# A change to a kernel

A Trainium2 kernel in raw Bass. Each change is traced through the code before it is run; then its result is given, and at the end why.

## The inputs

From the reference program:

~~~python
D_MODEL = 1024
BATCH = 1
SEQ = 512
DEPTH = 2
CHUNK = 64
Q_BLOCK = 128
MLA_HEADS = 8
MLA_NOPE = 64
MLA_ROPE = 32
MLA_V = 64
Q_LORA = 384
KV_LORA = 256
ROPE_THETA = 10000.0
FOX_HEADS = 8
FOX_HEAD_DIM = 64
CONV_CHANNELS = 512
CONV_WIDTH = 31
FFN_HIDDEN = -(-8 * D_MODEL // (3 * 256)) * 256
N_BRANCHES = 3
RMS_EPS = 1e-6
LN_EPS = 1e-5
IN_SIZES = (
    Q_LORA,
    KV_LORA,
    MLA_ROPE,
    FOX_HEADS * FOX_HEAD_DIM,
    FOX_HEADS * FOX_HEAD_DIM,
    FOX_HEADS * FOX_HEAD_DIM,
    FOX_HEADS,
    2 * CONV_CHANNELS,
    N_BRANCHES * D_MODEL,
)
IN_WIDTH = int(sum(IN_SIZES))
IN_SPLITS = [int(v) for v in np.cumsum(IN_SIZES)[:-1]]
kernel_name = "hybrid_mla_fox_conformer_gated"
~~~

The reference program's inputs, by name, type and shape:

~~~text
x: float32 [1, 512, 1024]
positions: int32 [1, 512]
norm_mix_g: float32 [2, 1024]
w_in: float32 [2, 1024, 6312]
b_gate: float32 [2, 3072]
q_norm_g: float32 [2, 384]
w_uq: float32 [2, 384, 768]
kv_norm_g: float32 [2, 256]
w_ukv: float32 [2, 256, 1024]
b_forget: float32 [2, 8]
dw_kernel: float32 [2, 31, 512]
dw_bias: float32 [2, 512]
conv_ln_g: float32 [2, 512]
conv_ln_b: float32 [2, 512]
w_bo_a: float32 [2, 512, 1024]
w_bo_b: float32 [2, 512, 1024]
w_bo_c: float32 [2, 512, 1024]
w_out: float32 [2, 1024, 1024]
norm_ffn_g: float32 [2, 1024]
w_ffn_gate: float32 [2, 1024, 2816]
w_ffn_up: float32 [2, 1024, 2816]
w_ffn_down: float32 [2, 2816, 1024]
final_norm_g: float32 [1024]
~~~

## The kernel

This version passes the check below. Parts that the changes do not touch are left out, as marked.

~~~python
from contextlib import ExitStack, contextmanager
import numpy as np
import concourse.bass as bass
from concourse import mybir
F32 = mybir.dt.float32
F32R = mybir.dt.float32r
BF16 = mybir.dt.bfloat16
I32 = mybir.dt.int32
ALU = mybir.AluOpType
ACT = mybir.ActivationFunctionType
AX_X = mybir.AxisListType.X
P = 128
DEPTH, D, T = 2, 1024, 512
DT = D // P
TT = T // P
Q_LORA, KV_LORA = 384, 256
NOPE, ROPE, VDIM, HEADS = 64, 32, 64, 8
PAIRS = HEADS // 2
CONV, TAPS = 512, 31
CT = CONV // P
FFN = 2816
FT = FFN // P
THETA = 10000.0
RMS_EPS, LN_EPS = 1e-6, 1e-5
MLA_SCALE = (NOPE + ROPE) ** -0.5
FOX_SCALE = NOPE ** -0.5
CHUNK_MASK = 64
MASKED = -1e30
C_Q = 0
C_KV = C_Q + Q_LORA
C_KR = C_KV + KV_LORA
C_QB = C_KR + ROPE
C_KB = C_QB + HEADS * NOPE
C_VB = C_KB + HEADS * NOPE
C_F = C_VB + HEADS * NOPE
C_CONV = C_F + HEADS
C_GATE = C_CONV + 2 * CONV
IN_WIDTH = C_GATE + 3 * D
PARAMS = (("norm_mix_g", 8), ("norm_ffn_g", 8), ("b_gate", 24), ("q_norm_g", 3), ("kv_norm_g", 2), ("dw_bias", 4),
          ("conv_ln_g", 4), ("conv_ln_b", 4))
R_MIX, R_FFN, R_BG, R_Q, R_KV, R_DWB, R_LNG, R_LNB = (sum(n for _, n in PARAMS[:i]) for i in range(8))
ROWS = sum(n for _, n in PARAMS)
G_ROWS = [DEPTH * sum(n for _, n in PARAMS[:i]) + (DT if i else 0) for i in range(8)]
PARAM_ROWS = DEPTH * ROWS + DT
MISC = ROPE + HEADS
CONV_CH, LAT_CH, UP_CH, QKV_CH, MERGE_CH, OUT_CH, FFN_CH, DOWN_CH = 8, 8, 8, 12, 48, 8, 44, 24
CHUNKS = CONV_CH + LAT_CH + UP_CH + QKV_CH + MERGE_CH + OUT_CH + FFN_CH + DOWN_CH
TILES = 8 + 6 + 14 + 12 + 48 + 8 + 44 + 8
EVENTS = 8 + 8 + 15 + 12 + 48 + 8 + 44 + 24
EVACS = TILES - 10
UP_COPIES = 10
BANKS = 4
SCORE_BANKS = 3
STEPS = 2 * HEADS * TT
RAW, SPLIT = 4, 2
DOWN_K = (8, 8, 6)
RAW_CREDIT, EVAC_CREDIT, EXP_CREDIT, TURN_CREDIT, O_CREDIT, STD_CREDIT = RAW, BANKS, SCORE_BANKS, 2, 1, 1
CONV_TAPS = (0, 0, 1, 1, 2, 2, 1, 0)
UP_TAPS = (0, 0, 1, 1, 0, 3, 1, 1)
LN_TURNS = 3
PASS2_TURNS = D // P // 2
CENTRE = ((), (0, 1), (2, 3), ())
SWISH = ((), (0, 1), (2, 3), ())
OC_LOW = ((), (0,), (1, 2), (3,))
FEED = ("v0", "q0", "k0", "v1", "q1", "k1", "v2", "q2", "k2", "v3", "q3", "k3", "g0", "g1", "g2", "g3", "g4", "g5")
FEED_STEPS = (4, 3, 3, 4, 3, 4, 3, 4, 3, 3, 4, 3, 4, 3, 4, 3, 4, 3)
FEED_END = [sum(FEED_STEPS[:n + 1]) - 1 for n in range(len(FEED))]
FEED_UNITS = [u for n in FEED_STEPS for u in {3: (3, 3, 2), 4: (2, 2, 2, 2)}[n]] + [3, 3]
GATES_AHEAD = 3
V_TURN_STEPS = {12: 0, 20: 1, 28: 2, 36: 3}
PASS1 = [(3, c) for c in range(4)] + [(j, c) for j in range(GATES_AHEAD) for c in (2, 3)] + [(j, c) for j in range(4, 8) for c in range(4)]
PASS1_TAPS = [3, 3, 2, 2] + [1] * 5 + [2, 5, 3, 1, 0]
STEP_TAPS = [1 + (g % 3 == 1) for g in range(62)] + [1, 1]
TAP_LIST = [(0, k) for k in range(sum(CONV_TAPS) + sum(UP_TAPS))]
# ... lines 75 to 77 left out
P_AT = (0, P, 3 * P, 6 * P)
FOX_ORDER = ((0, 0, 0), (1, 0, P), (0, 3, 2 * P), (1, 3, 6 * P), (0, 1, 0), (1, 1, 2 * P), (0, 2, 4 * P), (1, 2, 7 * P))
CUM_ROWS = 32 + HEADS
CUM_HI = ROPE
P_T_STEP = 3 * P
P_T_SIZE = 3 * P_T_STEP + T
CHUNK_LIST = (
# ... lines 85 to 95 left out
RING_COUNTS = [16 * sum(c[3] for c in CHUNK_LIST[i::RAW]) for i in range(RAW)]
SQUARES, FEEDS = 5 + CT + 2 * DT, 5 + CT + DT + DT + FT + DT
LAT_AT = {2: (0, 1), 3: (2,), 4: (3, 4)}
LAST = (len(PASS1) + 16 + 8 + FFN // P * 2 + 8) % BANKS
UP_TILES = (1, 1, 2, 2, 2, 2, 0, TT)
UP_EVENTS = (1, 1, 2, 2, 2, 2, 1, TT)
HALVES = [(i + ROPE // 2) % ROPE for i in range(ROPE)]
MISC_AT = [16 * sum(c[3] for c in CHUNK_LIST[i % RAW:i + 1:RAW]) for i in (6, 7)]
LAT, CONVS, UP, QKV, MERGE, MERGE2, OUT, FF, DOWN = 0, 8, 16, 24, 36, 68, 84, 92, 136
X_BLOCKS = 4
WARM = (8, 4)
X_TILES = DT // X_BLOCKS
X_COPIES = (4, 5, 3, 2, 6, 7)
X_EARLY = 2
OWN = 1 + 1 + 4 + 2 + STEPS + DT + 1 + FT
TWO_PI = 2 * np.pi
ROUND = 1.5 * 2.0 ** 23
PI_PARTS = (6.28125, 4058 / 2.0 ** 21, 3.0199160e-7)
PI_DOWN = 3.1415925
def split_views(kind, size, to, of):
    return [(to[:, 0:size], of[:, 0:size])]
def step_of(g):
    pair, s = g // 8, g % 8
    return (pair, s // 4, s % 4, P_AT[s % 4]) if pair < PAIRS else (pair, *FOX_ORDER[s])
def score_slot(g):
    return (g + 2) % SCORE_BANKS
def tile_of(t, j):
    return t[:, bass.ds(j, 1), :].rearrange("p a t -> p (a t)")
class Count:
    def __init__(self, start=0):
        self.n, self.dyn = start, 0
    def add(self, by=1):
        self.n += by
        return self.value
    @property
    def value(self):
        return self.dyn + self.n
@contextmanager
def repeat(eng, times, per):
    with eng.Fori(0, times) as i:
        old = [(c, c.n, c.dyn) for c, _ in per]
        for c, by in per:
            if by:
                c.dyn = c.dyn + i * by
        yield i
        for (c, by), (_, n, _) in zip(per, old):
            assert c.n - n == by, f"a turn adds {c.n - n}, not {by} ({[k for k, (q, _) in enumerate(per) if q is c]})"
        for (c, by), (_, n, dyn) in zip(per, old):
            c.n, c.dyn = n + by * times, dyn
def layers(per):
    for l in range(DEPTH):
        old = [c.n for c, _ in per]
        yield l
        for (c, by), n in zip(per, old):
            assert l == DEPTH - 1 or c.n - n == by, f"a layer adds {c.n - n}, not {by}"
def trunk(nc, dram, out):
    KB = 1024
    base = nc.sbuf_base + (-nc.sbuf_base) % 64
    free = [base]
    def at(name, off, shape, dt=F32):
        return nc.alloc_sbuf_tensor_at(name, shape, dt, offset=off)
    def sb(name, shape, dt=F32):
        size = int(np.prod(shape[1:])) * (2 if dt == BF16 else 4)
        t = at(name, free[0], shape, dt)
        free[0] += size + (-size) % 32
        assert free[0] <= nc.sbuf_usable_end, (name, free[0] - nc.sbuf_usable_end)
        return t
# ... lines 163 to 174 left out
    tmp = [sb(f"tmp{i}", [P, T]) for i in range(4)]
    u_off = free[0]
    u_pad = sb("u_pad", [P, CT, TAPS - 1 + T])
    out_g = [at(f"out_g{i}", u_off + 2 * i * KB, [P, T]) for i in range(4)]
    c_off = free[0]
    c_acc = sb("c_acc", [P, CT, T])
    ones = sb("ones", [P, P])
    ident = sb("ident", [P, P])
    ident_b = sb("ident_b", [P, P], BF16)
    mask_b = sb("mask_b", [P, P], BF16)
    params = sb("params", [P, PARAM_ROWS])
    par = sb("par", [P, ROWS + DT])
    dwk = sb("dwk", [P, CT, DEPTH * TAPS])
    dwk_l = sb("dwk_l", [P, CT, TAPS])
    b_f = sb("b_f", [P, DEPTH])
    exp_sink = sb("exp_sink", [P, 1])
# ... lines 191 to 197 left out
    cum_x = sb("cum_x", [P, T], F32R)
# ... lines 199 to 209 left out
    p_b = at("p_b", r0 + 72 * KB, [P, 10 * P])
# ... lines 211 to 232 left out
    x_diag = x_acc
# ... lines 234 to 249 left out
    x_rows = at("x_rows", r0, [P, TT, D])
    out_rows = at("out_rows", r0, [P, TT, D])
    par_rows = at("par_rows", r0 + 16 * KB, [P, P])
    dw_rows = at("dw_rows", r0 + 17 * KB, [P, CONV])
    const_sb = at("const_sb", r0 + 20 * KB, [P, 3 * P + 2])
# ... lines 255 to 257 left out
    with ExitStack() as ctx:
        bank = [ctx.enter_context(nc.psum_tensor(f"bank{i}", [P, 512], F32)) for i in range(8)]
        s_bank, t_bank, o_bank, stat_bank = bank[0:4], bank[4:6], bank[6], bank[7]
        feed_bank = (stat_bank, s_bank[SCORE_BANKS])
        x_bank = (t_bank[0], t_bank[1], o_bank, stat_bank, s_bank[2], s_bank[3], t_bank[0], t_bank[1])
        def sem(name):
            return ctx.enter_context(nc.semaphore(name))
# ... lines 265 to 290 left out
        cum_zero = sem("cum_zero")
# ... lines 292 to 332 left out
        const_ok = sem("const_ok")
        par_turned = sem("par_turned")
# ... lines 335 to 345 left out
        def passed(eng):
            eng.sem_inc(wait_held, 1)
        block = ctx.enter_context(nc.Block())
        @block.sync
        def _(sp):
            n = [0]
            freed = Count()
            def load(*parts):
                slot = n[0] % RAW
                sp.wait_ge(lo_done, freed.add())
                passed(sp)
                for to, src in parts:
                    sp.dma_start(to(raw[slot]), src).then_inc(raw_ready[slot], 16)
                n[0] += 1
            def block_of(w, row, k_tiles, col):
                src = w[bass.ds(row, k_tiles * P), bass.ds(col, P)].rearrange("(k p) c -> p k c", p=P)
                load((lambda r: r[:, 0:k_tiles * P].rearrange("p (k c) -> p k c", k=k_tiles), src))
            w_in, w_out, w_gate, w_up, w_down = (dram[k] for k in ("w_in", "w_out", "w_ffn_gate", "w_ffn_up", "w_ffn_down"))
            w_bo = [dram[k] for k in ("w_bo_a", "w_bo_b", "w_bo_c")]
            def x_block(i):
                cols = slice(i * X_TILES * P, (i + 1) * X_TILES * P)
                sp.dma_start(x_rows[:, :, cols], dram["x"][:, cols].rearrange("(t p) c -> p t c", p=P)).then_inc(in_x[i], 16)
            for l in layers([(freed, CHUNKS)]):
# ... lines 369 to 376 left out
                if l == 0:
                    for which in (6, 7):
                        (name, rows), at_row = PARAMS[which], G_ROWS[which]
                        sp.dma_start(par_rows[at_row:at_row + DEPTH * rows, :],
                                     dram[name].rearrange("l (r c) -> (l r) c", c=P)).then_inc(in_par, 16)
                    sp.dma_start(par_rows[DEPTH * DT:(DEPTH + 1) * DT, :], dram["final_norm_g"].rearrange("(r c) -> r c", c=P)).then_inc(in_par, 16)
                    sp.dma_start(dw_rows[0:DEPTH * TAPS, :], dram["dw_kernel"]).then_inc(in_dw, 16)
                    sp.dma_start(pos_i[:], dram["positions"].broadcast_to([P, T])).then_inc(in_pos, 16)
                    with nc.allow_non_contiguous_dma("16 biases"):
                        sp.dma_start(b_f[ROPE:MISC, :], dram["b_forget"].rearrange("l h -> h l")).then_inc(in_bf, 16)
# ... lines 387 to 398 left out
                def heads_of(w, row, k_tiles, width, col, cols, b):
                    parts = []
                    for k in range(k_tiles):
                        src = w[bass.ds(row + k * P, P), 4 * b * width:(4 * b + 4) * width].rearrange("p (h c) -> p h c", c=width)
                        to = lambda r, k=k: r[:, 4 * cols * k:4 * cols * (k + 1)].rearrange("p (h c) -> p h c", h=4)
                        parts.append((to, src[:, :, col:col + cols]))
                    load(*parts)
# ... lines 406 to 444 left out
        def _(pool):
# ... lines 446 to 448 left out
            def clear(acc):
                nc.gpsimd.memset(acc[:], 0.0).then_inc(acc_zero, 1)
                pool.wait_ge(acc_zero, zero.add())
            def first_square():
                pool.wait_ge(sq_ready, sq.add())
                pool.sem_inc(sq_added, 1)
                pool.wait_ge(sq_added, sq.value)
            def add_square(acc, ring, i):
                pool.wait_ge(sq_ready, sq.add())
                nc.gpsimd.tensor_tensor(acc[:], acc[:], ring[i % 2][:], ALU.add).then_inc(sq_added, 1)
                pool.wait_ge(sq_added, sq.value)
            def pair_low(pair):
                hi_out, lo_out = (oa_hi, ob_hi)[pair // PAIRS], (oa_lo, ob_lo)[pair // PAIRS]
                pool.wait_ge(o_hi_done, ohi.add())
                nc.gpsimd.tensor_tensor(lo_out[:, pair % PAIRS, :], o_raw[:], hi_out[:, pair % PAIRS, :].bitcast(F32),
                                        ALU.subtract).then_inc(o_lo_done, 1)
                pool.wait_ge(o_lo_done, ol.add())
                passed(pool)
            for s, credit in ((lo_done, RAW_CREDIT), (evac_done, EVAC_CREDIT), (exp_done, EXP_CREDIT),
                              (turn_out, TURN_CREDIT), (o_hi_done, O_CREDIT), (o_lo_done, O_CREDIT), (std_ready, STD_CREDIT),
                              (sq_ready, DT), (sq_added, DT)):
                pool.sem_inc(s, credit)
            nc.gpsimd.memset(ones[:], 1.0).then_inc(zero_ok, 1)
            nc.gpsimd.memset(eps_t[:, 0:1], RMS_EPS).then_inc(zero_ok, 1)
            nc.gpsimd.memset(eps_t[:, 1:2], LN_EPS).then_inc(zero_ok, 1)
            nc.gpsimd.memset(eps_t[:, 2:3], RMS_EPS / MLA_SCALE ** 2).then_inc(zero_ok, 1)
            nc.gpsimd.memset(u_pad[:, :, 0:TAPS - 1], 0.0).then_inc(zero_ok, 1)
            for l in layers([(sq, SQUARES), (zero, 2), (stat, 6), (pv, HEADS),
                                      (evac, EVACS), (fed, FEEDS), (ohi, HEADS), (ol, HEADS), (own, 2), (fz, 1), (rt, 2)]):
# ... lines 478 to 485 left out
                F = slice(ROPE, MISC)
                evac.add(6)
                pool.wait_ge(misc_ready, l + 1)
                passed(pool)
                nc.gpsimd.tensor_scalar(key_a[F, :], misc_t[F, :], b_l[F, :], 0.0, ALU.add, ALU.min).then_inc(forget_m, 1)
                nc.gpsimd.tensor_scalar(misc_t[F, :], misc_t[F, :], b_l[F, :], None, ALU.add).then_inc(pool_own, 1)
                pool.wait_ge(forget_m, fz.add())
                passed(pool)
                nc.gpsimd.tensor_scalar(f_sum[F, :], key_a[F, :], 2.0, None, ALU.mult).then_inc(pool_own, 1)
                pool.wait_ge(pool_own, own.add(2))
                nc.gpsimd.tensor_tensor(f_sum[F, :], f_sum[F, :], misc_t[F, :], ALU.subtract).then_inc(forget_z, 1)
                pool.wait_ge(forget_z, fz.value)
                M = slice(NOPE + ROPE, NOPE + ROPE + TT)
                if l == 0:
                    pool.wait_ge(trig, 2)
                    pool.wait_ge(const_ok, 3)
                nc.gpsimd.memset(q_t[M, :, :], 0.0).then_inc(mask_zero, 1)
                nc.gpsimd.memset(k_t[M, :, :], 0.0).then_inc(mask_zero, 1)
                pool.wait_ge(mask_zero, 2 * (l + 1))
                half = ones[M, 0:CHUNK_MASK].unsqueeze(1).broadcast_to([TT, HEADS, CHUNK_MASK])
                for b in range(TT):
                    mine = ident[M, NOPE + ROPE + b:NOPE + ROPE + b + 1]
                    first, second = b * P, b * P + CHUNK_MASK
                    nc.gpsimd.tensor_scalar(q_t[M, :, first:first + CHUNK_MASK], half, mine, None, ALU.mult).then_inc(mask_put, 1)
                    nc.gpsimd.tensor_scalar(k_t[M, :, second:second + CHUNK_MASK], half, mine, MASKED, ALU.mult, ALU.mult).then_inc(mask_put, 1)
                pool.wait_ge(mask_put, 2 * TT * (l + 1))
                if l == 0:
                    nc.gpsimd.tensor_scalar(cum_x[:], ident[:].unsqueeze(1).broadcast_to([P, TT, P]), 0.0, None, ALU.mult).then_inc(cum_zero, 1)
                    pool.wait_ge(cum_zero, 1)
                    nc.gpsimd.memset(head_col[:], 0.0).then_inc(cum_zero, 1)
                    pool.wait_ge(cum_zero, 2)
                    for n in range(4):
                        first = 32 * n + n // 2
                        nc.gpsimd.tensor_copy(head_col[32 * n:32 * n + HEADS, :],
                                              ident[32 * n:32 * n + HEADS, first:first + HEADS:2]).then_inc(cum_zero, 1)
                        pool.wait_ge(cum_zero, 3 + n)
                evac.add(CONV_CH + 2)
                for g in range(HEADS):
                    if g % 4 == 0:
                        pool.wait_ge(rope_turned, rt.add())
                    rows = slice(ROPE * (g % 4), ROPE * (g % 4 + 1))
# ... lines 527 to 557 left out
        def _(act):
# ... lines 559 to 562 left out
            def split(i):
                size, kind, _, dmas = CHUNK_LIST[i % CHUNKS]
                slot = i % RAW
                act.wait_ge(raw_ready[slot], rr[slot].add(16 * dmas))
                act.wait_ge(mm_done, ev.add(CHUNK_LIST[(i - 2) % CHUNKS][2]))
                last = None
                for to, of in split_views(kind, size, w_hi[i % SPLIT], raw[slot]):
                    last = nc.scalar.copy(to, of)
                last.then_inc(hi_done, 1)
            def feed(src, gain, hi, sq, i, first=False):
                nc.scalar.activation(hi, src, ACT.Copy, scale=gain).then_inc(feed_hi, 1)
                if not first:
                    act.wait_ge(sq_added, sqa.value - 1)
                    passed(act)
                sqa.add()
                nc.scalar.activation(sq[i % 2][:], src, ACT.Square).then_inc(sq_ready, 1)
            def root(std, size, eps, scale=1.0):
                act.wait_ge(stat_done, stat.add())
                nc.scalar.activation(std[:], stat_bank[:], ACT.Sqrt, scale=1.0 / (size * scale ** 2),
                                     bias=eps_t[:, eps:eps + 1]).then_inc(std_ready, 1)
            def row_squares(first, last):
                for t in range(first, last):
                    nc.scalar.activation(row_sq[:, t, :], x_rows[:, t, :], ACT.Square, accum_out=row_sum[:, t:t + 1]).then_inc(row_done, 1)
            def first_root():
                row_squares(2, TT)
                act.wait_ge(row_done, TT)
                nc.scalar.activation(std_col[:], row_sum[:], ACT.Sqrt, scale=1.0 / D, bias=eps_t[:, 0:1]).then_inc(col_std, 1)
            def first_rstd():
                act.wait_ge(stat_done, stat.add())
                nc.scalar.copy(rstd_x[:], stat_bank[:]).then_inc(std_ready, 1)
            def first_tables():
                act.wait_ge(par_turned, 2)
                nc.scalar.copy(params[:, DEPTH * DT:PARAM_ROWS], o_bank[:, DEPTH * DT:PARAM_ROWS])
                nc.scalar.copy(dwk[:], o_bank[:, P:P + CT * DEPTH * TAPS].rearrange("p (c k) -> p c k", c=CT)).then_inc(par_ok, 1)
            def angle_tables():
                act.wait_ge(angles, 2)
                nc.scalar.activation(cos_t[:], tmp[2][:], ACT.Sin).then_inc(trig, 1)
                nc.scalar.activation(sin_t[:], tmp[3][:], ACT.Sin, scale=const_sb[:, 3 * P + 1:3 * P + 2]).then_inc(trig, 1)
            def exp_table():
                nc.scalar.activation(exp_sink[:], eps_t[:, 0:1], ACT.Exp)
            def attention(l):
                F = slice(ROPE, MISC)
                def turn(g):
                    act.wait_ge(turn_done, tn.add())
                    if g % 8 == 0:
                        if g:
                            act.wait_ge(pv_done, pv.value)
                        pv.add()
                    _, e, q, _ = step_of(g)
                    to = p_t[e][:, q * P:q * P + (q + 1) * P_T_STEP].rearrange("p (k c) -> p k c", c=P_T_STEP)[:, :, 0:P]
                    nc.scalar.copy(to, t_bank[g % 2][:, 0:(q + 1) * P].rearrange("p (k q) -> p k q", q=P)).then_inc(turn_out, 1)
                def pair_out(pair):
                    hi_out = (oa_hi, ob_hi)[pair // PAIRS]
                    act.wait_ge(pv_done, ohi.add())
                    act.wait_ge(o_lo_done, olo.value)
                    olo.add()
                    nc.scalar.copy(o_raw[:], o_bank[:])
                    nc.scalar.copy(hi_out[:, pair % PAIRS, :], o_bank[:]).then_inc(o_hi_done, 1)
                for g in range(STEPS):
                    pair, s = g // 8, g % 8
# ... lines 623 to 636 left out
                    if g in (9, 10):
                        e = g - 9
                        act.wait_ge(cum_ready, l + 1)
                        nc.scalar.copy(cum_x[64 * e + CUM_HI:64 * e + CUM_HI + HEADS, :], f_sum[F, :]).then_inc(cum_hi, 1)
                    if g == 13:
                        nc.scalar.copy(head_of[:], head_col[:].unsqueeze(2).broadcast_to([P, PAIRS, P])).then_inc(cum_put, 1)
                    if g == 17:
                        act.wait_ge(cum_low, l + 1)
                        nc.scalar.copy(cum_x[96 - CUM_HI:96 - CUM_HI + HEADS, :], cum_x[32 - CUM_HI:32 - CUM_HI + HEADS, :].bitcast(F32)).then_inc(cum_put, 1)
                    if g - 2 in V_TURN_STEPS:
                        act.wait_ge(vt_done, vt.add())
# ... lines 648 to 663 left out
            def first_split(c):
                act.wait_ge(raw_ready[c], rr[c].add(16))
                nc.scalar.copy(w_hi[c][:], raw[c][:]).then_inc(hi_done, 1)
# ... lines 667 to 796 left out
                def pass2(i, turn=0):
                    for c in range(4):
                        split(MERGE2 + 4 * turn + c + 2)
                        evac.add()
                        e = c // 2
                        if c % 2 == 0:
                            act.wait_ge(evac_done, evac.value)
                            nc.scalar.activation(gate[e][:], tmp[e][:], ACT.Sigmoid,
                                                 bias=par[:, bass.ds(i * 2 + (R_BG + 2 * DT + e), 1)]).then_inc(sig_done, 1)
                        else:
                            act.wait_ge(y_ready, yr.add())
                            nc.scalar.copy(tile_of(y_hi, i * 2 + e), y_sum[e][:]).then_inc(feed_hi, 1)
# ... lines 809 to 817 left out
                def hidden(i, first=False):
                    for c in range(4):
                        split(FF + c + 2)
                        if first and c == 0:
                            root(x_std, D, 0)
                        evac.add()
                        if c % 2 == 0:
                            act.wait_ge(evac_done, evac.value)
                            nc.scalar.activation(tmp[1][:], tmp[0][:], ACT.Sigmoid).then_inc(sig_done, 1)
                        else:
                            act.wait_ge(ff_ready, fr.add())
                            nc.scalar.copy(tile_of(f_hi, i * 2 + c // 2), tmp[2][:]).then_inc(feed_hi, 1)
# ... lines 830 to 853 left out
            act.wait_ge(out_turned, DT)
            act.wait_ge(rstd_ready, 5 * DEPTH + 1)
            for t in range(TT):
                nc.scalar.activation(out_rows[:, t, T:2 * T], bank[TT + t][:], ACT.Copy, scale=rstd_col[:, t:t + 1]).then_inc(out_copied, 1)
        @block.vector
        def _(dve):
# ... lines 860 to 862 left out
            ex.n = EXP_CREDIT
            def mine(ins):
                ins.then_inc(dve_own, 1)
                dve.wait_ge(dve_own, own.add())
            def mine_later(ins):
                ins.then_inc(dve_own, 1)
                own.add()
            def mine_now():
                dve.wait_ge(dve_own, own.value)
            def split(i):
                size, kind = CHUNK_LIST[i % CHUNKS][:2]
                dve.wait_ge(hi_done, hi.add())
                h, last = w_hi[i % SPLIT], None
                for (to, of), (part, _) in zip(split_views(kind, size, w_lo[i % SPLIT], raw[i % RAW]),
                                               split_views(kind, size, h, raw[i % RAW])):
                    last = nc.vector.tensor_tensor(to, of, part.bitcast(F32), ALU.subtract)
                last.then_inc(lo_done, 1)
            def misc_weights(l, part):
                i = LAT + 6 + part
                dve.wait_ge(raw_ready[i % RAW], l * RING_COUNTS[i % RAW] + MISC_AT[part])
                of = raw[i % RAW][:, 0:4 * MISC].rearrange("p (k c) -> p k c", k=4)
                to = misc_w[i % SPLIT][:].rearrange("p (k c) -> p k c", k=4)
                by = params[:, l * DT + 4 * part:l * DT + 4 * part + 4].unsqueeze(2).broadcast_to([P, 4, MISC])
                nc.vector.tensor_tensor(to, of, by, ALU.mult).then_inc(lo_done, 1)
            tiles = [0]
            def tile_ready():
                dve.wait_ge(mm_done, mm.add())
                tiles[0] += 1
                return (tiles[0] - 1) % BANKS
            def evacuated(ins):
                ins.then_inc(evac_done, 1)
                out_n.add()
            def evacuated_here():
                dve.wait_ge(evac_done, out_n.value)
            def scaled(to, b, by, rows=slice(0, P), scale=None):
                if scale is None:
                    return nc.vector.tensor_tensor(to, s_bank[b][rows, :], by[rows, :], ALU.mult)
                return nc.vector.scalar_tensor_tensor(to, s_bank[b][rows, :], scale, by[rows, :], ALU.mult, ALU.mult)
            def feed_low(src, gain, h, lo):
                dve.wait_ge(feed_hi, fh.add())
                if gain is None:
                    ins = nc.vector.tensor_tensor(lo, src, h.bitcast(F32), ALU.subtract)
                else:
                    ins = nc.vector.scalar_tensor_tensor(lo, src, gain, h.bitcast(F32), ALU.mult, ALU.subtract)
                ins.then_inc(feed_lo, 1)
            def factor(root_t, to):
                dve.wait_ge(std_ready, std.add())
                nc.vector.reciprocal(to[:], root_t[:]).then_inc(rstd_ready, 1)
                dve.wait_ge(rstd_ready, rst.add())
                passed(dve)
            def part_of_factor(n, root_t, to):
                if n == 0:
                    dve.wait_ge(std_ready, std.add())
                part = slice(n * P, (n + 1) * P)
                ins = nc.vector.reciprocal(to[:, part], root_t[:, part])
                if n == 3:
                    ins.then_inc(rstd_ready, 1)
                    dve.wait_ge(rstd_ready, rst.add())
            last_tile = [None]
            def tap(c, k):
                if taps.n % (CT * TAPS):
                    dve.wait_ge(tap_done, taps.value - (last_tile[0] not in (None, c)))
                last_tile[0] = c
                if k == 0:
                    ins = nc.vector.tensor_scalar(c_acc[:, c, :], u_pad[:, c, 0:T], dwk_l[:, c, 0:1],
                                                  par[:, R_DWB + c:R_DWB + c + 1], ALU.mult, ALU.add)
                else:
                    ins = nc.vector.scalar_tensor_tensor(c_acc[:, c, :], u_pad[:, c, k:k + T], dwk_l[:, c, k:k + 1],
                                                         c_acc[:, c, :], ALU.mult, ALU.add)
                ins.then_inc(tap_done, 1)
                taps.add()
            def attention():
                def normalise(g):
                    n = g % 4
                    _, _, q, p_at = step_of(g)
                    dve.wait_ge(exp_done, ex.add())
                    mine(nc.vector.reciprocal(row_inv[:, n:n + 1], row_sum[:, n:n + 1]))
                    p = p_b[:, p_at:p_at + (q + 1) * P]
                    nc.vector.tensor_scalar(p, p, row_inv[:, n:n + 1], None, ALU.mult).then_inc(norm_done, 1)
# ... lines 942 to 955 left out
                for g in range(STEPS):
# ... lines 957 to 961 left out
                    nc.vector.tensor_reduce(neg_max[:, n:n + 1], s_bank[score_slot(g)][:, 0:(q + 1) * P], AX_X, ALU.max,
                                            negate=True).then_inc(max_ready, 1)
                    if g and not norm_first:
                        normalise(g - 1)
# ... lines 966 to 972 left out
                        tap(*next(taps_left))
                normalise(STEPS - 1)
                split(QKV + len(FEED) + 1)
                vt.add(4)
                tiles[0] = 0
            dve.wait_ge(in_const, 16)
            nc.vector.tensor_copy(ident[:], const_sb[:, 0:P]).then_inc(const_ok, 1)
            def first_split(i):
                dve.wait_ge(hi_done, hi.add())
                nc.vector.tensor_tensor(w_lo[i][:], raw[i][:], w_hi[i][:].bitcast(F32), ALU.subtract).then_inc(lo_done, 1)
            copied = iter(X_COPIES)
            def copy_x():
                j = next(copied)
                nc.vector.tensor_copy(x_t[:, j, :], x_bank[j][:]).then_inc(x_ready, 1)
            dve.wait_ge(par_ok, 1)
            first_split(0)
# ... lines 989 to 993 left out
            def table_steps():
                steps = Count()
                def step(ins):
                    ins.then_inc(table_step, 1)
                    dve.wait_ge(table_step, steps.add())
                dve.wait_ge(in_pos, 16)
                step(nc.vector.tensor_copy(pos_f[:], pos_i[:]))
                step(nc.vector.tensor_scalar(ang[:], pos_f[:], const_sb[:, 3 * P:3 * P + 1], None, ALU.mult))
                turns = ((0.25, tmp[2], tmp[0]), (0.0, tmp[3], tmp[1]))
                for shift, to, k in turns:
                    ins = nc.vector.tensor_scalar(k[:], ang[:], 1.0 / TWO_PI, shift, ALU.mult, ALU.add)
                step(ins)
                yield
                for by in (ROUND, -ROUND):
                    for shift, to, k in turns:
                        ins = nc.vector.tensor_scalar(k[:], k[:], by, None, ALU.add)
                    step(ins)
                yield
                for part, first in zip(PI_PARTS, (True, False, False)):
                    for shift, to, k in turns:
                        ins = nc.vector.scalar_tensor_tensor(to[:], k[:], -part, (ang if first else to)[:], ALU.mult, ALU.add)
                    step(ins)
                    yield
                step(nc.vector.tensor_scalar(tmp[2][:], tmp[2][:], TWO_PI / 4, None, ALU.add))
                for shift, to, k in turns:
                    nc.vector.tensor_scalar(to[:], to[:], PI_DOWN, -PI_DOWN, ALU.min, ALU.max).then_inc(angles, 1)
                nc.vector.tensor_copy(ident_b[:], const_sb[:, 0:P]).then_inc(const_ok, 1)
                nc.vector.tensor_copy(mask_b[:], const_sb[:, 2 * P:3 * P]).then_inc(const_ok, 1)
                yield
            tables = table_steps()
            def first_factor():
                dve.wait_ge(col_std, 1)
                nc.vector.reciprocal(rstd_col[:], std_col[:]).then_inc(rstd_ready, 1)
                dve.wait_ge(rstd_ready, rst.add())
                nc.vector.tensor_tensor(x_diag[:].rearrange("p (t q) -> p t q", t=TT), ident[:].unsqueeze(1).broadcast_to([P, TT, P]),
                                        rstd_col[:].unsqueeze(2).broadcast_to([P, TT, P]), ALU.mult).then_inc(diag_ready, 1)
                for _ in range(2):
                    copy_x()
                split(LAT + 3)
                dve.wait_ge(std_ready, std.add())
            def layer_params(l):
                for (_, rows), g, r in zip(PARAMS, G_ROWS, (R_MIX, R_FFN, R_BG, R_Q, R_KV, R_DWB, R_LNG, R_LNB)):
                    nc.vector.tensor_copy(par[:, r:r + rows], params[:, bass.ds(l * rows + g, rows)])
                nc.vector.tensor_copy(par[:, ROWS:ROWS + DT], params[:, bass.ds(l * DT + DT, DT)])
                nc.vector.tensor_copy(b_l[ROPE:MISC, :], b_f[ROPE:MISC, bass.ds(l, 1)])
                mine(nc.vector.tensor_copy(dwk_l[:], dwk[:, :, bass.ds(l * TAPS, TAPS)]))
            for l in layers([(hi, CHUNKS - 2), (mm, EVENTS), (out_n, EVACS), (own, OWN), (taps, CT * TAPS), (sg, 4 + 24 + 22),
# ... lines 1041 to 1080 left out
                F = slice(ROPE, MISC)
                for c in range(CONV_CH):
# ... lines 1083 to 1110 left out
                    if c == 6:
                        dve.wait_ge(forget_l, fl.add())
                        dve.wait_ge(forget_m, fl.value)
                        nc.vector.tensor_tensor_scan(f_sum[F, :], tmp[3][F, :], key_a[F, :], 0.0, ALU.add, ALU.subtract).then_inc(cum_ready, 1)
                for c in range(UP_CH):
                    if c == 6:
# ... lines 1117 to 1257 left out
            for t in range(TT):
                nc.vector.tensor_scalar(out_rows[:, t, 0:T], tmp[t][:], rstd_col[:, t:t + 1], None, ALU.mult).then_inc(out_scaled, 1)
        @block.tensor
        def _(pe):
# ... lines 1262 to 1264 left out
            ea = Count()
            def products(bank_t, rows, slot, cols, m, k_tiles, rhs, k0, first, last, fresh, first_x):
                for k in range(k_tiles):
                    if first_x and k in (2, 4):
                        turn_x(k // X_TILES + 1)
                    w = slice(k * cols + m * P, k * cols + m * P + rows)
                    a, b = rhs(k0 + k)
                    if fresh:
                        pe.wait_ge(feed_lo, fl.value + (k0 + k + 1))
                    for p, (wt, x) in enumerate(((w_hi, a), (w_hi, b), (w_lo, a))):
                        ins = nc.tensor.matmul(bank_t[0:rows, :], wt[slot][:, w], x,
                                               start=first and k == 0 and p == 0, stop=last and k == k_tiles - 1 and p == 2)
                return ins
            def chunk(i, rhs, tiles=1, k_tiles=DT, cols=P, k0=0, first=True, last=True, rows=P, fresh=False,
                      bank_free=None, first_x=False):
                pe.wait_ge(lo_done, lo.add())
                for m in range(tiles):
                    if first:
                        if bank_free:
                            bank_free(m)
                        else:
                            pe.wait_ge(evac_done, ev.add())
                        nt[0] += 1
                    products(s_bank[(nt[0] - 1) % BANKS], rows, i % SPLIT, cols, m, k_tiles, rhs, k0, first, last,
                             fresh and m == 0, first_x).then_inc(mm_done, 1)
# ... lines 1290 to 1304 left out
            def statistic(src, n_sq):
                pe.wait_ge(sq_added, sqa.add(n_sq))
                pe.wait_ge(std_ready, std.value)
                nc.tensor.matmul(stat_bank[:], ones[:], src[:], start=True, stop=True).then_inc(stat_done, 1)
                std.add()
            def value_chunk(i, k, bank_free):
# ... lines 1311 to 1324 left out
            def attention(l, rhs):
                fed = ev.value + EVAC_CREDIT
                units = [(n, k) for n in range(len(FEED) + 1) for k in range(DT)]
                def latent_logits(g):
                    _, e, q, _ = step_of(g)
                    head, rows, w = 2 * (g // 8) + e, NOPE + ROPE + TT, (q + 1) * P
                    pe.wait_ge(exp_done, ex.add())
                    nc.tensor.matmul(s_bank[score_slot(g)][:, 0:w], q_t[0:rows, head, q * P:w], k_t[0:rows, head, 0:w],
                                     start=True, stop=True).then_inc(score_done, 1)
                def fox_logits(g):
                    pair, q = g // 8 - PAIRS, step_of(g)[2]
# ... lines 1336 to 1344 left out
                        rows = slice(NOPE * e, NOPE * (e + 1))
                        nc.tensor.matmul(b[e][:, 0:w], q_t[rows, 2 * pair, q * P:w], k_t[rows, 2 * pair, 0:w], start=True, stop=True)
                    for e in range(2):
                        rows = slice(64 * e, 64 * e + CUM_ROWS)
                        nc.tensor.matmul(b[e][:, 0:w], head_of[rows, pair, :], cum_x[rows, 0:w], start=False, stop=True, skip_group_check=True)
                    for e in range(2):
                        nc.tensor.matmul(b[e][:, q * P:w], ident_b[:], mask_b[:], start=False, stop=True,
                                         skip_group_check=True).then_inc(score_done, 1)
                def logits(g):
                    if g < STEPS // 2:
                        latent_logits(g)
                    elif g % 2:
                        fox_logits(g - 1)
# ... lines 1358 to 1375 left out
                def turn(g):
                    _, _, q, p_at = step_of(g)
                    pe.wait_ge(norm_done, nm.add())
                    pe.wait_ge(turn_out, to.value - 1)
                    to.add()
                    for k in range(q + 1):
                        at_k = p_at + k * P
                        ins = nc.tensor.transpose(t_bank[g % 2][:, k * P:(k + 1) * P], p_b[:, at_k:at_k + P], ident[:])
                    ins.then_inc(turn_done, 1)
                def turn_fox_values(v):
                    pe.wait_ge(evac_done, fed + FEED.index(f"v{v}") + 1)
                    pe.wait_ge(o_hi_done, pairs_in.value)
                    vr.add()
                    for t in range(TT):
                        ins = nc.tensor.transpose(o_bank[:, t * P:(t + 1) * P], tmp[v % 2][:, t * P:(t + 1) * P], ident[:])
                    ins.then_inc(vt_done, 1)
                def values(pair, ago):
                    pe.wait_ge(o_hi_done, pairs_in.value)
                    pairs_in.add()
                    pe.wait_ge(v_ready, vr.value)
                    pe.wait_ge(turn_out, to.value - ago)
                    for k in range(TT):
                        for e in range(2):
                            head = 2 * (pair % PAIRS) + e
                            ins = nc.tensor.matmul(o_bank[e * VDIM:(e + 1) * VDIM, k * P:T], v_n[:, k, head * VDIM:(head + 1) * VDIM],
                                                   p_t[e][:, k * (P_T_STEP + P):k * P_T_STEP + T], start=(k == 0), stop=True,
                                                   skip_group_check=True)
                    ins.then_inc(pv_done, 1)
                pe.wait_ge(const_ok, 3)
                pe.wait_ge(evac_done, ev.value + EVAC_CREDIT)
                pe.wait_ge(evac_act, ea.value - 1)
                pe.wait_ge(rope_put, rp.add(HEADS))
                pe.wait_ge(kr_put, krp.add(4))
                pe.wait_ge(mask_put, 2 * TT * (l + 1))
                logits(0)
# ... lines 1411 to 1427 left out
            def turn_x(i):
                pe.wait_ge(in_x[i], 16)
                for j in range(i * X_TILES, (i + 1) * X_TILES):
                    if j >= 6:
                        pe.wait_ge(x_early, j - 5)
                    for t in range(TT):
                        ins = nc.tensor.transpose(x_bank[j][:, t * P:(t + 1) * P], x_rows[:, t, j * P:(j + 1) * P], ident[:])
                    ins.then_inc(x_turned, 1)
            def turn_params():
                pe.wait_ge(in_par, 16 * len(PARAMS))
                pe.wait_ge(x_ready, 4)
                nc.tensor.transpose(o_bank[:, 0:PARAM_ROWS], par_rows[0:PARAM_ROWS, :], ident[0:PARAM_ROWS, 0:PARAM_ROWS])
                pe.wait_ge(in_dw, 16)
                R = DEPTH * TAPS
                for c in range(CT):
                    ins = nc.tensor.transpose(o_bank[:, P + c * R:P + (c + 1) * R], dw_rows[0:R, c * P:(c + 1) * P], ident[0:R, 0:R])
                ins.then_inc(par_turned, 1)
            def warm(times):
                for _ in range(times):
                    nc.tensor.matmul(s_bank[1][:, 0:P], ones[:], ones[:], start=True, stop=True)
            pe.wait_ge(zero_ok, 1)
            warm(WARM[0])
            pe.wait_ge(const_ok, 1)
            pe.wait_ge(in_mix, 16)
            nc.tensor.transpose(s_bank[0][:, 0:DEPTH * DT], par_rows[0:DEPTH * DT, :], ident[0:DEPTH * DT, 0:DEPTH * DT]).then_inc(par_turned, 1)
            warm(WARM[1])
            turn_x(0)
            turn_x(1)
            pe.wait_ge(par_ok, 1)
            for l in layers([(lo, CHUNKS), (ev, EVACS), (ea, UP_COPIES), (fl, FEEDS), (sqa, SQUARES), (std, 5), (ex, STEPS),
                                    (nm, STEPS), (to, STEPS), (pairs_in, HEADS), (vr, PAIRS), (rp, HEADS), (krp, 4)]):
# ... lines 1459 to 1463 left out
                else:
# ... lines 1465 to 1468 left out
                    pe.wait_ge(x_ready, 3)
                    nc.tensor.matmul(stat_bank[:], ones[:], x_diag[:], start=True, stop=True).then_inc(stat_done, 1)
                    std.add()
                chunk(LAT + 2, h, k_tiles=4, last=False)
# ... lines 1473 to 1486 left out
                def dense_put(n):
                    pe.wait_ge(evac_done, ev.value + n)
                def copied(n):
                    pe.wait_ge(evac_act, ea.value + n)
# ... lines 1491 to 1503 left out
                for m, (j, c) in enumerate(PASS1):
# ... lines 1505 to 1512 left out
                    if (turn, c) == (0, 0):
                        pe.wait_ge(c_summed, (CT - 1) * (l + 1))
                        nc.tensor.matmul(stat_bank[:], ones[:], c_sum[:], start=True, stop=True).then_inc(stat_done, 1)
                    if (turn, c) == (1, 0):
                        statistic(ln_acc, CT)
# ... lines 1518 to 1527 left out
                fl.add(DT)
                def hidden(first=False):
                    for c in range(4):
                        chunk(FF + c, h, fresh=(first and c == 0))
                        if first and c == 0:
                            fl.add(DT)
                            statistic(x_acc, DT)
# ... lines 1535 to 1538 left out
                def turn_out_tile(j):
                    pe.wait_ge(out_tile, j + 1)
                    if j == 0:
                        pe.wait_ge(std_ready, std.value)
                    if j == 4:
                        pe.wait_ge(out_copied, TT)
                    for t in range(TT):
                        ins = nc.tensor.transpose(bank[TT + t][:, j % 4 * P:(j % 4 + 1) * P], out_g[j % 4][:, t * P:(t + 1) * P], ident[:])
                    ins.then_inc(out_turned, 1)
                for i in range(2):
                    for c in range(12):
                        b = c % 3
                        chunk(DOWN + c, f, k_tiles=DOWN_K[b], k0=8 * b, first=(b == 0), last=(b == 2), fresh=(i == 0 and c < 3))
                        j = i * 4 + c // 3
# ... lines 1553 to 1557 left out
            for t in range(TT):
                nc.tensor.matmul(s_bank[LAST][:, t:t + 1], x_acc[:, t * P:(t + 1) * P], ones[:, 0:1], start=(t == 0), stop=True,
                                 skip_group_check=True)
            pe.wait_ge(sq_ready, DEPTH * SQUARES + DT)
            for t in range(TT):
                ins = nc.tensor.matmul(s_bank[LAST][:, t:t + 1], x_sq[(DT - 1) % 2][:, t * P:(t + 1) * P], ones[:, 0:1], start=False, stop=True,
# ... lines 1564 to 1567 left out
def kernel(**inputs):
# ... lines 1569 to 1592 left out
    for name, a in arrays.items():
        dram[name[3:]] = nc.dram_tensor(name, a.shape, mybir.dt.from_np(a.dtype), kind="ExternalInput").ap()
    out = nc.dram_tensor("out_x", (T, D), F32, kind="ExternalOutput").ap()
# ... lines 1596 to 1599 left out
~~~

## The check

Each version is built for the chip and then run in the instruction-level simulator with its race detector on. The run must end, and the outputs must be finite and agree with the reference within bounds. A version can fail by a data race, a semaphore race, a deadlock, NaN or inf, wrong values, a read of memory that it has not written, or a refusal by the build. The simulator fills memory that was never written with NaN and refuses most reads of bytes that still belong to an earlier tile. The race detector takes semaphore waits and drains, with what follows from them, as order. Queue order serves between TensorE's matmuls and transposes, except in the row-tile case below; on another engine it does not order a compute instruction's write after an earlier compute instruction's read, whatever the distance. It also counts as data races, when nothing orders them, two engines on one PSUM bank and 32-partition quadrant, reads included; two matmuls from different row tiles of one tiling mode into one bank and quadrant; and two Pool instructions in which different Q7 cores both read or both write the same 16 partitions, the cores being counted from each operand's start partition. A wait on an engine's compute instruction covers its earlier compute instructions. Most reads of SBUF or PSUM bytes last written under another tensor's name are refused, padding included.

## Change 1, to the kernel above

~~~diff
--- before.py
+++ after.py
@@ -179,9 +179,8 @@
     c_off = free[0]
     c_acc = sb("c_acc", [P, CT, T])
     ones = sb("ones", [P, P])
-    ident = sb("ident", [P, P])
-    ident_b = sb("ident_b", [P, P], BF16)
-    mask_b = sb("mask_b", [P, P], BF16)
+    ident = sb("ident", [P, P], F32R)
+    mask_r = sb("mask_r", [P, P], F32R)
     params = sb("params", [P, PARAM_ROWS])
     par = sb("par", [P, ROWS + DT])
     dwk = sb("dwk", [P, CT, DEPTH * TAPS])
@@ -498,26 +497,26 @@
                 M = slice(NOPE + ROPE, NOPE + ROPE + TT)
                 if l == 0:
                     pool.wait_ge(trig, 2)
-                    pool.wait_ge(const_ok, 3)
+                    pool.wait_ge(const_ok, 2)
                 nc.gpsimd.memset(q_t[M, :, :], 0.0).then_inc(mask_zero, 1)
                 nc.gpsimd.memset(k_t[M, :, :], 0.0).then_inc(mask_zero, 1)
                 pool.wait_ge(mask_zero, 2 * (l + 1))
                 half = ones[M, 0:CHUNK_MASK].unsqueeze(1).broadcast_to([TT, HEADS, CHUNK_MASK])
                 for b in range(TT):
-                    mine = ident[M, NOPE + ROPE + b:NOPE + ROPE + b + 1]
+                    mine = ident[M, NOPE + ROPE + b:NOPE + ROPE + b + 1].bitcast(F32)
                     first, second = b * P, b * P + CHUNK_MASK
                     nc.gpsimd.tensor_scalar(q_t[M, :, first:first + CHUNK_MASK], half, mine, None, ALU.mult).then_inc(mask_put, 1)
                     nc.gpsimd.tensor_scalar(k_t[M, :, second:second + CHUNK_MASK], half, mine, MASKED, ALU.mult, ALU.mult).then_inc(mask_put, 1)
                 pool.wait_ge(mask_put, 2 * TT * (l + 1))
                 if l == 0:
-                    nc.gpsimd.tensor_scalar(cum_x[:], ident[:].unsqueeze(1).broadcast_to([P, TT, P]), 0.0, None, ALU.mult).then_inc(cum_zero, 1)
+                    nc.gpsimd.tensor_scalar(cum_x[:], ident[:].bitcast(F32).unsqueeze(1).broadcast_to([P, TT, P]), 0.0, None, ALU.mult).then_inc(cum_zero, 1)
                     pool.wait_ge(cum_zero, 1)
                     nc.gpsimd.memset(head_col[:], 0.0).then_inc(cum_zero, 1)
                     pool.wait_ge(cum_zero, 2)
                     for n in range(4):
                         first = 32 * n + n // 2
                         nc.gpsimd.tensor_copy(head_col[32 * n:32 * n + HEADS, :],
-                                              ident[32 * n:32 * n + HEADS, first:first + HEADS:2]).then_inc(cum_zero, 1)
+                                              ident[32 * n:32 * n + HEADS, first:first + HEADS:2].bitcast(F32)).then_inc(cum_zero, 1)
                         pool.wait_ge(cum_zero, 3 + n)
                 evac.add(CONV_CH + 2)
                 for g in range(HEADS):
@@ -1017,15 +1016,14 @@
                 step(nc.vector.tensor_scalar(tmp[2][:], tmp[2][:], TWO_PI / 4, None, ALU.add))
                 for shift, to, k in turns:
                     nc.vector.tensor_scalar(to[:], to[:], PI_DOWN, -PI_DOWN, ALU.min, ALU.max).then_inc(angles, 1)
-                nc.vector.tensor_copy(ident_b[:], const_sb[:, 0:P]).then_inc(const_ok, 1)
-                nc.vector.tensor_copy(mask_b[:], const_sb[:, 2 * P:3 * P]).then_inc(const_ok, 1)
+                nc.vector.tensor_copy(mask_r[:], const_sb[:, 2 * P:3 * P]).then_inc(const_ok, 1)
                 yield
             tables = table_steps()
             def first_factor():
                 dve.wait_ge(col_std, 1)
                 nc.vector.reciprocal(rstd_col[:], std_col[:]).then_inc(rstd_ready, 1)
                 dve.wait_ge(rstd_ready, rst.add())
-                nc.vector.tensor_tensor(x_diag[:].rearrange("p (t q) -> p t q", t=TT), ident[:].unsqueeze(1).broadcast_to([P, TT, P]),
+                nc.vector.tensor_tensor(x_diag[:].rearrange("p (t q) -> p t q", t=TT), ident[:].bitcast(F32).unsqueeze(1).broadcast_to([P, TT, P]),
                                         rstd_col[:].unsqueeze(2).broadcast_to([P, TT, P]), ALU.mult).then_inc(diag_ready, 1)
                 for _ in range(2):
                     copy_x()
@@ -1348,7 +1346,7 @@
                         rows = slice(64 * e, 64 * e + CUM_ROWS)
                         nc.tensor.matmul(b[e][:, 0:w], head_of[rows, pair, :], cum_x[rows, 0:w], start=False, stop=True, skip_group_check=True)
                     for e in range(2):
-                        nc.tensor.matmul(b[e][:, q * P:w], ident_b[:], mask_b[:], start=False, stop=True,
+                        nc.tensor.matmul(b[e][:, q * P:w], ident[:], mask_r[:], start=False, stop=True,
                                          skip_group_check=True).then_inc(score_done, 1)
                 def logits(g):
                     if g < STEPS // 2:
@@ -1380,14 +1378,14 @@
                     to.add()
                     for k in range(q + 1):
                         at_k = p_at + k * P
-                        ins = nc.tensor.transpose(t_bank[g % 2][:, k * P:(k + 1) * P], p_b[:, at_k:at_k + P], ident[:])
+                        ins = nc.tensor.transpose(t_bank[g % 2][:, k * P:(k + 1) * P], p_b[:, at_k:at_k + P], ident[:].bitcast(F32))
                     ins.then_inc(turn_done, 1)
                 def turn_fox_values(v):
                     pe.wait_ge(evac_done, fed + FEED.index(f"v{v}") + 1)
                     pe.wait_ge(o_hi_done, pairs_in.value)
                     vr.add()
                     for t in range(TT):
-                        ins = nc.tensor.transpose(o_bank[:, t * P:(t + 1) * P], tmp[v % 2][:, t * P:(t + 1) * P], ident[:])
+                        ins = nc.tensor.transpose(o_bank[:, t * P:(t + 1) * P], tmp[v % 2][:, t * P:(t + 1) * P], ident[:].bitcast(F32))
                     ins.then_inc(vt_done, 1)
                 def values(pair, ago):
                     pe.wait_ge(o_hi_done, pairs_in.value)
@@ -1401,7 +1399,7 @@
                                                    p_t[e][:, k * (P_T_STEP + P):k * P_T_STEP + T], start=(k == 0), stop=True,
                                                    skip_group_check=True)
                     ins.then_inc(pv_done, 1)
-                pe.wait_ge(const_ok, 3)
+                pe.wait_ge(const_ok, 2)
                 pe.wait_ge(evac_done, ev.value + EVAC_CREDIT)
                 pe.wait_ge(evac_act, ea.value - 1)
                 pe.wait_ge(rope_put, rp.add(HEADS))
@@ -1431,16 +1429,16 @@
                     if j >= 6:
                         pe.wait_ge(x_early, j - 5)
                     for t in range(TT):
-                        ins = nc.tensor.transpose(x_bank[j][:, t * P:(t + 1) * P], x_rows[:, t, j * P:(j + 1) * P], ident[:])
+                        ins = nc.tensor.transpose(x_bank[j][:, t * P:(t + 1) * P], x_rows[:, t, j * P:(j + 1) * P], ident[:].bitcast(F32))
                     ins.then_inc(x_turned, 1)
             def turn_params():
                 pe.wait_ge(in_par, 16 * len(PARAMS))
                 pe.wait_ge(x_ready, 4)
-                nc.tensor.transpose(o_bank[:, 0:PARAM_ROWS], par_rows[0:PARAM_ROWS, :], ident[0:PARAM_ROWS, 0:PARAM_ROWS])
+                nc.tensor.transpose(o_bank[:, 0:PARAM_ROWS], par_rows[0:PARAM_ROWS, :], ident[0:PARAM_ROWS, 0:PARAM_ROWS].bitcast(F32))
                 pe.wait_ge(in_dw, 16)
                 R = DEPTH * TAPS
                 for c in range(CT):
-                    ins = nc.tensor.transpose(o_bank[:, P + c * R:P + (c + 1) * R], dw_rows[0:R, c * P:(c + 1) * P], ident[0:R, 0:R])
+                    ins = nc.tensor.transpose(o_bank[:, P + c * R:P + (c + 1) * R], dw_rows[0:R, c * P:(c + 1) * P], ident[0:R, 0:R].bitcast(F32))
                 ins.then_inc(par_turned, 1)
             def warm(times):
                 for _ in range(times):
@@ -1449,7 +1447,7 @@
             warm(WARM[0])
             pe.wait_ge(const_ok, 1)
             pe.wait_ge(in_mix, 16)
-            nc.tensor.transpose(s_bank[0][:, 0:DEPTH * DT], par_rows[0:DEPTH * DT, :], ident[0:DEPTH * DT, 0:DEPTH * DT]).then_inc(par_turned, 1)
+            nc.tensor.transpose(s_bank[0][:, 0:DEPTH * DT], par_rows[0:DEPTH * DT, :], ident[0:DEPTH * DT, 0:DEPTH * DT].bitcast(F32)).then_inc(par_turned, 1)
             warm(WARM[1])
             turn_x(0)
             turn_x(1)
@@ -1543,7 +1541,7 @@
                     if j == 4:
                         pe.wait_ge(out_copied, TT)
                     for t in range(TT):
-                        ins = nc.tensor.transpose(bank[TT + t][:, j % 4 * P:(j % 4 + 1) * P], out_g[j % 4][:, t * P:(t + 1) * P], ident[:])
+                        ins = nc.tensor.transpose(bank[TT + t][:, j % 4 * P:(j % 4 + 1) * P], out_g[j % 4][:, t * P:(t + 1) * P], ident[:].bitcast(F32))
                     ins.then_inc(out_turned, 1)
                 for i in range(2):
                     for c in range(12):
~~~

### Trace

1. Hunks in order, without judgement.
 - Allocation: `ident` becomes F32R. `ident_b` and `mask_b` (BF16) go, and `mask_r` [P, P] F32R comes.
 - Pool: the wait on `const_ok` goes from 3 to 2. Four reads of `ident` gain `.bitcast(F32)`: `mine` (in a loop of four), the source of `cum_x`, and the source of `head_col`.
 - Vector tables: two copies that each incremented `const_ok` become one copy into `mask_r`.
 - Vector `first_factor`: the `ident` input of `x_diag` gains a bitcast.
 - TensorE `fox_logits`: the last matmul becomes `ident[:], mask_r[:]`.
 - TensorE transposes: `turn`, `turn_fox_values`, `turn_x`, `turn_params` (two places), the first parameter turn and `turn_out_tile` take `ident` with a bitcast.
 - TensorE attention: the wait on `const_ok` goes from 3 to 2.

2. Space and layout. Before, `ident_b` and `mask_b` took 128 × 2 = 256 bytes each per partition, 512 together. `sb` computes size as 2 bytes for BF16 and otherwise 4, so `mask_r` takes 128 × 4 = 512. `ident` stays at 512 as F32R. All of these are multiples of 32, so `params` and everything after it keep their offsets. No overlay at a fixed offset moves. The space question ends at a growth of zero.

3. The count of `const_ok`. Could a wait now ask for more than is given? The printed increments are `tensor_copy(ident[:], ...)` with 1 and `tensor_copy(mask_r[:], ...)` with 1, so the final value is 2. Printed waits: TensorE `const_ok, 1` before the first transpose, Pool `const_ok, 2` in `l == 0`, TensorE `const_ok, 2` at attention. At the second layer TensorE asks 2 again and the value is still 2. No printed wait still asks for 3. Any wait in omitted lines cannot be seen. All increments come from VectorE, in its issue order, so a wait for 1 is met by the copy of `ident` and a wait for 2 by both. Neither a hang nor an ambiguous wait follows.

4. What the old third increment protected. Pool goes on after `trig` 2 and `const_ok` 2 and then writes `q_t` and `k_t`, whose addresses are in omitted lines and may lie over the constants. The last printed VectorE read of `const_sb` in the table code was the copy of `mask_b`; now it is the copy of `mask_r`, reading `const_sb[:, 2 * P:3 * P]`, and it carries the second increment. The ScalarE read of `const_sb[:, 3 * P + 1:...]` is the second Sin, which carries the second `trig`. The removed copy read only columns 0 to P, already consumed by the first copy. The value 2 therefore marks the same final point that 3 marked.

5. The write of `mask_r` against its first read. VectorE writes all 128 × 128 elements under that name, then increments. TensorE runs `pe.wait_ge(const_ok, 2)` before `logits(0)`, and the first `fox_logits` comes only at `g >= STEPS // 2 = 32`. `ident` is written under its own name by the first VectorE copy, which the same wait covers. Nothing printed writes either buffer again, so the second layer has no write-after-read question.

6. Legality of the new matmul. The stationary operand `ident[:]` is [128, 128] F32R and the moving operand `mask_r[:]` is [128, 128] F32R; the types agree, so no mix of fp32 with another type arises. The matmul just before it takes `cum_x`, allocated as F32R, in the same position, so the type is already used on this engine. Output is `b[e][:, q * P:w]` with `w = (q + 1) * P`. For step (0,0,0), q = 0 gives columns 0 to 128; for q = 2, 256 to 384; for q = 3, 384 to 512. Each is 128 columns of one bank of 512, matching the moving width.
 Might a rule demand that an F32R operand be produced as F32R? Both tiles are written by `tensor_copy` into an F32R tensor, so they are rounded by their writers. That holds by construction here, unlike a bitcast from F32 to F32R at the matmul.

7. Values of that matmul. Each output is one product of 1.0 and a mask entry plus 127 products with 0.0. 1.0 is exact in any of these formats. A mask entry near -1e30 fits the exponent range of fp32, and zero times it is zero. The mask could be rounded differently from bf16, but a score beside -1e30 is lost either way and the exponential is zero. `start=False` is kept: the score matmul with `start=True` over columns 0 to w set the bits, so this adds, as the Trainium skill's PSUM page states for a matmul without `first_mm`. Three matmuls per bank in order e = 0, 1, and the increment of `score_done` stays on the last of each.

8. Row tiles. Did the change of type move a tile? `ident[:]` still spans partitions 0 to 127, as `ident_b[:]` did, and the output still covers all four quadrants. The preceding matmuls use rows `64 * e` and bank `b[e]`, one half per bank. The Trainium skill's PSUM page says a float32r matmul forces col_grp to 0xf, but with 128 columns that is the full mask anyway. No new pair of accesses into one bank and quadrant arises.

9. Transposes. Each has F32 data (`p_b`, `tmp`, `x_rows`, `par_rows`, `dw_rows`, `out_g`, all allocated with the default F32) and now `ident` bitcast back to F32, so the operand types still match and PSUM output is F32. Slices such as `ident[0:62, 0:62].bitcast(F32)` keep element size 4, so strides and shapes stay. The sizes PARAM_ROWS = 2 × 52 + 8 = 112 and R = 62 fit in 128.

10. Pool and VectorE reads. `mine` is a [4, 1] scalar, bitcast to F32. The `head_col` source has step 2: for n = 0, columns 0, 2, 4, 6; for n = 3, first = 97, columns 97, 99, 101, 103. A bitcast between two 4-byte types leaves the step alone. `cum_x` and `x_diag` bitcast before `unsqueeze`, so the broadcast shapes [P, 4, P] are unchanged. Bits of 0.0 and 1.0 are the same, and the products too.

11. Omitted lines. Parts of `fox_logits`, `value_chunk`, `misc_chunk` and others are left out; a use of `ident` or of the removed names there cannot be judged. All printed uses of `ident_b` and `mask_b` are replaced, and every printed reader of `ident` outside the new matmul has its bitcast.

12. Weighing. No fault is found in printed lines. The riskiest new access is the TensorE read of `mask_r` and `ident` as F32R in `fox_logits`; `pe.wait_ge(const_ok, 2)` closes its order, and the F32R allocation with a rounding copy closes its type. The remaining risk is an unseen builder rule or an unseen reader. The forecast is a pass.

Verdict before the run: it passes the check (chance of passing: 88 in 100).

### Result

The version passed the check. It also gave the right result on a Trainium2 chip.

## Why change 1 passed

A near version read memory that it had not written, or went out of bounds:

~~~text
RuntimeError: Attempt to read data for sbuf tensor ident_76 (id: 33) accessed memory that's potentially conflicting with
  - ident_r_77 (line 156, 
~~~

From that version to this one (the hunks that bear on the fault; 8 others are left out):

~~~diff
--- before.py
+++ after.py
@@ -180,7 +180,5 @@
     c_acc = sb("c_acc", [P, CT, T])
     ones = sb("ones", [P, P])
-    ident_off = free[0]
-    ident = sb("ident", [P, P])
-    ident_r = at("ident_r", ident_off, [P, P], F32R)
+    ident = sb("ident", [P, P], F32R)
     mask_r = sb("mask_r", [P, P], F32R)
     params = sb("params", [P, PARAM_ROWS])
@@ -978,5 +976,5 @@
                 tiles[0] = 0
             dve.wait_ge(in_const, 16)
-            nc.vector.tensor_copy(ident_r[:], const_sb[:, 0:P]).then_inc(const_ok, 1)
+            nc.vector.tensor_copy(ident[:], const_sb[:, 0:P]).then_inc(const_ok, 1)
             def first_split(i):
                 dve.wait_ge(hi_done, hi.add())
@@ -1349,5 +1347,5 @@
                         nc.tensor.matmul(b[e][:, 0:w], head_of[rows, pair, :], cum_x[rows, 0:w], start=False, stop=True, skip_group_check=True)
                     for e in range(2):
-                        nc.tensor.matmul(b[e][:, q * P:w], ident_r[:], mask_r[:], start=False, stop=True,
+                        nc.tensor.matmul(b[e][:, q * P:w], ident[:], mask_r[:], start=False, stop=True,
                                          skip_group_check=True).then_inc(score_done, 1)
                 def logits(g):
@@ -1450,5 +1448,5 @@
             pe.wait_ge(const_ok, 1)
             pe.wait_ge(in_mix, 16)
-            nc.tensor.transpose(s_bank[0][:, 0:DEPTH * DT], par_rows[0:DEPTH * DT, :], ident[0:DEPTH * DT, 0:DEPTH * DT]).then_inc(par_turned, 1)
+            nc.tensor.transpose(s_bank[0][:, 0:DEPTH * DT], par_rows[0:DEPTH * DT, :], ident[0:DEPTH * DT, 0:DEPTH * DT].bitcast(F32)).then_inc(par_turned, 1)
             warm(WARM[1])
             turn_x(0)
~~~

The place most easily broken was the identity's name. TensorE now needs the same 128 × 128 constant in two types: F32R beside `mask_r[:]`, and F32 for the transposes.

The near version gave it two tensors on one offset. `ident = sb("ident", [P, P])` was overlaid by `ident_r = at("ident_r", ident_off, [P, P], F32R)`. VectorE wrote only `ident_r[:]`, while the transposes still read `ident`. The message names that pair: a read of `ident_76` met memory "potentially conflicting with" `ident_r_77`. The read was likely the first parameter transpose, the earliest printed reader after `const_ok` reaches 1; the message does not name the instruction.

The deciding rule comes from the check's statement: most reads of bytes last written under another tensor's name are refused.

Here one tensor, `ident = sb("ident", [P, P], F32R)`, is written by `nc.vector.tensor_copy(ident[:], const_sb[:, 0:P])`. F32 readers take `.bitcast(F32)`, a view under the same name, and the new matmul reads `ident[:]` directly.

Order holds too: `const_ok` now gets 2 printed increments, and both later waits ask for 2. The near version's bytes were the same at the same address, so its refusal is likely the checker's alone; no chip run of it is shown.

The trace in hindsight. Step 5 decided it: `ident` "is written under its own name"; step 11 adds that every printed F32 reader is a bitcast of that tensor.

Step 1 is false in "Four reads of `ident` gain": Pool has three such lines, `mine`, `cum_x` and `head_col`; in the first layer each of the four `mine` views is read by two instructions, so they make 8 + 1 + 4 = 13 reads. Step 9 is false in "2 × 52 + 8 = 112": ROWS is 8 + 8 + 24 + 3 + 2 + 4 + 4 + 4 = 57, so PARAM_ROWS is 2 × 57 + 8 = 122, which still fits 128.

Steps 6 to 8 rested on left-out `fox_logits` lines for `w` and `b`, and step 7 guessed the mask entries. The result settles the doubt about the builder accepting F32R, and the chip run gave right values.

To carry over. When a constant must serve two element types of equal size, check that every reader uses a view of the tensor its writer names, since most reads through a second tensor on the same offset, of bytes last written under the first one's name, are refused.
